# A change to a kernel

A Trainium2 kernel in raw Bass. Each change is traced through the code before it is run; then its result is given, and at the end why.

## The inputs

From the reference program:

~~~python
D_MODEL = 1024
BATCH = 1
SEQ = 1024
DEPTH = 2
CHUNK = 64
HEAD_DIM = 64
N_HEADS_A = 8
N_HEADS_B = 8
D_A = N_HEADS_A * HEAD_DIM
D_B = N_HEADS_B * HEAD_DIM
D_MIX = D_A + D_B
IN_COLS = 2 * D_A + 3 * D_B
GMLP_BLOCK = 128
ATT_LEFT_CHUNKS = 8
ATT_BAND = (ATT_LEFT_CHUNKS + 1) * CHUNK
REL_CLIP = 128
N_REL = 2 * REL_CLIP + 1
CONV_WIDTH = 31
D_CONV = D_MODEL
D_FF = ((-(-8 * D_MODEL // 3)) + 255) // 256 * 256
N_EVEN = (DEPTH + 1) // 2
N_ODD = DEPTH // 2
EPS = 1e-6
NEG_INF = -1e30
kernel_name = "hybrid_gmlp_relattn_conformerconv_encoder"
_drawn_inputs = setup_inputs
def setup_inputs(seed: int = 0) -> dict:
    key = jax.random.key(seed)
    ks = jax.random.split(key, 24)
    f32 = jnp.float32
    nrm = lambda k, shape, scale: jax.random.normal(k, shape, f32) * scale
    return {
        "x": nrm(ks[0], (BATCH, SEQ, D_MODEL), 1.0),
        "w_in": nrm(ks[1], (N_EVEN, D_MODEL, IN_COLS), D_MODEL ** -0.5),
        "w_out": nrm(ks[2], (N_EVEN, D_MIX, D_MODEL), D_MIX ** -0.5),
        "a_ln_g": 1.0 + nrm(ks[3], (N_EVEN, D_A), 0.05),
        "a_ln_b": nrm(ks[4], (N_EVEN, D_A), 0.02),
        "a_ws": nrm(ks[5], (N_EVEN, N_HEADS_A, GMLP_BLOCK, GMLP_BLOCK), GMLP_BLOCK ** -0.5),
        "a_bs": 1.0 + nrm(ks[6], (N_EVEN, N_HEADS_A, GMLP_BLOCK), 0.1),
        "b_rel": nrm(ks[7], (N_EVEN, N_HEADS_B, N_REL), 0.2),
        "c_w1": nrm(ks[8], (N_ODD, D_MODEL, 2 * D_CONV), D_MODEL ** -0.5),
        "c_b1": nrm(ks[9], (N_ODD, 2 * D_CONV), 0.02),
        "c_dw": nrm(ks[10], (N_ODD, CONV_WIDTH, D_CONV), CONV_WIDTH ** -0.5),
        "c_bdw": nrm(ks[11], (N_ODD, D_CONV), 0.02),
        "c_ln_g": 1.0 + nrm(ks[12], (N_ODD, D_CONV), 0.05),
        "c_ln_b": nrm(ks[13], (N_ODD, D_CONV), 0.02),
        "c_w2": nrm(ks[14], (N_ODD, D_CONV, D_MODEL), D_CONV ** -0.5),
        "c_b2": nrm(ks[15], (N_ODD, D_MODEL), 0.02),
        "g_mix": 1.0 + nrm(ks[16], (DEPTH, D_MODEL), 0.05),
        "g_ffn": 1.0 + nrm(ks[17], (DEPTH, D_MODEL), 0.05),
        "f_wg": nrm(ks[18], (DEPTH, D_MODEL, D_FF), D_MODEL ** -0.5),
        "f_wu": nrm(ks[19], (DEPTH, D_MODEL, D_FF), D_MODEL ** -0.5),
        "f_wd": nrm(ks[20], (DEPTH, D_FF, D_MODEL), D_FF ** -0.5),
        "g_final": 1.0 + nrm(ks[21], (D_MODEL,), 0.05),
    }
def setup_inputs(seed=0):
    import zlib
    import numpy as np
    out = dict(_drawn_inputs(seed))
    spreads = {}
    factors = {'a_ln_g': 2.973,
     'a_ln_b': 7.28,
     'b_rel': 4.524,
     'c_b1': 5.29,
     'c_bdw': 3.173,
     'c_ln_b': 6.085,
     'c_b2': 3.855,
     'c_ln_g': 2.754}
    for name, (base, spread) in spreads.items():
        noise = np.random.default_rng([zlib.crc32(name.encode()), seed]).standard_normal(out[name].shape)
        drawn = base * np.exp(spread * noise) if base else spread * noise
        out[name] = __import__('jax').numpy.asarray(drawn.astype(out[name].dtype))
    for name, factor in factors.items():
        out[name] = (out[name] * factor).astype(out[name].dtype)
    return out
~~~

## The kernel

This version passes the check below. Parts that the changes do not touch are left out, as marked.

~~~python
from contextlib import ExitStack
import concourse.bass as bass
from concourse import mybir
F32 = mybir.dt.float32
F32R = mybir.dt.float32r
ALU = mybir.AluOpType
ACT = mybir.ActivationFunctionType
AX = mybir.AxisListType
P = 128
T = 1024
D = 1024
NT = D // P
HALF = 512
HEADS = 8
HD = 64
D_FF = 2816
FT = D_FF // P
GROUPS = (8, 8, 6)
CONV_W = 31
PAD = CONV_W - 1
POOL_TAPS = (0, 8) + (10,) * (NT - 3) + (7,)
PE_TAPS = (0,) * (NT - 2) + (12, 10)
EPS = 1e-6
NEG = -1e30
QUAD = 4
PAIR = 2
BAND = 640
SKEW = 256
EXT = 384
PROBS = 4
UNITS = 16
AHEAD = 4
FILL = (4, 4, 4, 4, 4, 4, 3, 3, 2) + (0,) * 7
HALF_ENDS = (1, 3, 5, 8)
DMA_RING = 1024
SBUF_FREE = DMA_RING + 128
IN_CHUNKS = 20
PRE_CHUNKS = 14
COLS = {}
# ... lines 40 to 44 left out
N_COLS = _at
def build(nc, x, w_in, w_out, w_ws, b_bs, ln_g, ln_b, rel_ext, rel_far, per_channel, w_c1, w_c2, w_gu, w_dn, out):
    ctx = ExitStack()
    with ctx:
        K = 1024
        X0, PH, PL, RAW, WH, WL, RS, CON, ARENA = (SBUF_FREE + n for n in (
            0, 32 * K, 64 * K, 96 * K, 112 * K, 120 * K, 128 * K, 132 * K, 132 * K + 3328))
        QH, QL, TMP = ARENA, ARENA + 32 * K, ARENA + 64 * K
        def at(name, shape, offset, dt=F32):
            return nc.alloc_sbuf_tensor_at(name, shape, dt, offset=offset)
# ... lines 55 to 64 left out
        ones = at("ones", [P, P], CON + 1536)
        ident = at("ident", [P, P], CON + 2048)
        small = at("small", [P, 64], CON + 2560)
        eps = small[:, 0:1]
        far = small[:, 1:9]
        assert N_COLS * 4 <= 1536
        au = at("au", [P, 8, T], QH)
        vb_tok = at("vb_tok", [P, 8, 512], QH)
        vb = at("vb", [P, 4, T], QL)
        va_tok = at("va_tok", [P, 8, 512], QL + 16 * K)
        ws = at("ws", [P, HEADS, P], TMP)
        lng = at("lng", [P, 512], TMP + 4 * K)
        lnb = at("lnb", [P, 512], TMP + 6 * K)
        bsb = at("bsb", [P, 4, P], TMP + 8 * K)
        skew = at("skew", [P, HEADS, SKEW], TMP)
        q_fix = at("q_fix", [P, T], QL + 16 * K)
        k_fix = at("k_fix", [P, T], QL + 20 * K)
        v_fix = at("v_fix", [P, 8, P], QL + 24 * K)
        q_next = at("q_next", [P, T], QL + 28 * K)
        k_next = at("k_next", [P, T], QL + 12 * K)
        yb = at("yb", [P, 3, T], QL)
        probs_t = at("probs_t", [P, BAND], TMP + 20 * K)
        skew_fix = at("skew_fix", [P, 2, SKEW], TMP + 8 * K)
        probs = at("probs", [P, PROBS, BAND], TMP + 10 * K)
        sumsq = at("sumsq", [P, T], TMP + 10 * K)
        square = at("square", [P, T], TMP + 14 * K)
        gate = at("gate", [P, T], TMP)
        up = at("up", [P, T], TMP + 4 * K)
        act = at("act", [P, T], TMP + 18 * K)
        z_pad = [at(f"z_pad{n}", [P, T + PAD], PH + 4352 * n) for n in range(2)]
        pool_sum = [at(f"pool_sum{n}", [P, T], PH + (9 + 4 * n) * K) for n in range(2)]
        scaled = [at(f"scaled{n}", [P, T], PH + (17 + 4 * n) * K) for n in range(3)]
        diagonals = at("diagonals", [P, 8, P], TMP + 14 * K)
        y = at("y", [P, NT, T], PL)
        centred_sq = at("centred_sq", [P, NT, T], PH)
        tap_diagonals = [at("tap_diagonals0", [P, 16, P], TMP + 10 * K), at("tap_diagonals1", [P, 16, P], RAW + 8 * K)]
        silus = (gate, up, act, sumsq)
        o_fin = at("o_fin", [P, NT, T], PH)
        ps = nc.alloc_psum_tensor("ps", [P, 8, HALF], F32)
        def pair(j):
            return ps[:, 2 * j:2 * j + 2, :].rearrange("p a n -> p (a n)")
        rel_rows = nc.dram_tensor("rel_rows", (P, HEADS * EXT), F32, kind="Internal").ap()
        def sem(name):
            return nc.alloc_semaphore(name)
# ... lines 109 to 113 left out
        gemm_done, evacuated = sem("gemm_done"), sem("evacuated")
# ... lines 115 to 117 left out
        gelu_done = sem("gelu_done")
        va_turned, va_copied, vb_turned, vb_copied = sem("va_turned"), sem("va_copied"), sem("vb_turned"), sem("vb_copied")
        ln_stats, ln_var_ready, ln_root, va_step = sem("ln_stats"), sem("ln_var_ready"), sem("ln_root"), sem("va_step")
        gates_done, gates_evacuated, ya_ready = sem("gates_done"), sem("gates_evacuated"), sem("ya_ready")
        mix_hi_ready, mix_ready, mix_last_ready = sem("mix_hi_ready"), sem("mix_ready"), sem("mix_last_ready")
        qk_fixed, v_fixed, skew_fixed, yb_taken = sem("qk_fixed"), sem("v_fixed"), sem("skew_fixed"), sem("yb_taken")
        half_done, half_taken = sem("half_done"), sem("half_taken")
        scores_done, near_biased, near_ready = sem("scores_done"), sem("near_biased"), sem("near_ready")
        shift_ready, exp_done, prob_step, probs_ready = sem("shift_ready"), sem("exp_done"), sem("prob_step"), sem("probs_ready")
        probs_turned, probs_t_ready, pv_done = sem("probs_turned"), sem("probs_t_ready"), sem("pv_done")
        yb_hi_ready, skew_masked, mask_set = sem("yb_hi_ready"), sem("skew_masked"), sem("mask_set")
        silu_done, product_ready, act_hi_ready, act_ready = sem("silu_done"), sem("product_ready"), sem("act_hi_ready"), sem("act_ready")
        sigmoid_done, tap_done, z_cleared = sem("sigmoid_done"), sem("tap_done"), sem("z_cleared")
        cln_sums, cln_centred, cln_added, cln_added_pool = sem("cln_sums"), sem("cln_centred"), sem("cln_added"), sem("cln_added_pool")
        cln_scaled, cln_silu, cln_step = sem("cln_scaled"), sem("cln_silu"), sem("cln_step")
        diagonals_set, pe_taps_done = sem("diagonals_set"), sem("pe_taps_done")
        z_ready, tap_scaled, tap_folded = sem("z_ready"), sem("tap_scaled"), sem("tap_folded")
        column_sums, column_root, column_step, rows_ready = sem("column_sums"), sem("column_root"), sem("column_step"), sem("rows_ready")
        s_hi_ready, s_even_ready, s_odd_ready = sem("s_hi_ready"), sem("s_even_ready"), sem("s_odd_ready")
        out_ready, out_stored = sem("out_ready"), sem("out_stored")
        def before(n, counts):
            return sum(counts[:n]) if type(n) is int else n * counts[2] + (sum(counts[:2]) - 2 * counts[2])
        def scaled_before(n):
            return before(n, POOL_TAPS)
        def folded_before(n):
            return before(n, [max(taps - 1, 0) for taps in POOL_TAPS])
        VE_TAPS = [CONV_W - a - b for a, b in zip(POOL_TAPS, PE_TAPS)]
        def taps_before(n):
            return before(n, [taps + 1 for taps in VE_TAPS])
        def conv_pairs(body, pe_like):
            body(0)
            with pe_like.Fori(1, NT // 2 - 1) as i:
                body(i)
            body(NT // 2 - 1)
        def keys(t):
            tiles = min(t + 1, 5)
            near = min(tiles, 2) * P
            return tiles, near, tiles * P - near
        START = 1
# ... lines 157 to 175 left out
        def _(sp):
            def load_pairs(c0, first, pairs, src):
                with sp.Fori(first, pairs) as r:
                    i = sp.snap(r)
                    for j in range(PAIR):
                        sp.wait_ge(w_lo_ready, i * PAIR + (c0 + j - 1))
                        s = src(i, j)
                        sp.dma_start(raw[:, j, 0:s.shape[-1]], s).then_inc(raw_loaded[j], 16)
# ... lines 184 to 193 left out
            for hh in range(2):
                sp.dma_start(bsb[64 * hh:64 * hh + 64, :, :],
                             bass.AP(tensor=b_bs.tensor, offset=hh * P, ap=[[0, HD], [2 * P, 4], [1, P]])).then_inc(tables_loaded, 16)
            sp.dma_start(far, bass.AP(tensor=rel_far.tensor, offset=0, ap=[[0, P], [1, HEADS]])).then_inc(tables_loaded, 16)
            sp.dma_start(rel_rows, bass.AP(tensor=rel_ext.tensor, offset=0, ap=[[0, P], [1, HEADS * EXT]])).then_inc(rel_spread, 16)
# ... lines 199 to 218 left out
        def _(pool):
            pool.memset(ones[:, :], 1.0).then_inc(consts_set, 1)
            pool.memset(eps, EPS).then_inc(eps_set, 1)
            pool.memset(ident[:, :], 0.0).then_inc(ident_set, 1)
            pool.wait_ge(ident_set, 1)
# ... lines 224 to 227 left out
            def low(c, s):
                pool.wait_ge(w_hi_ready, c + 1)
                pool.tensor_tensor(w_lo[:, s, :], raw[:, s, :], w_hi[:, s, :].bitcast(F32), ALU.subtract).then_inc(w_lo_ready, 1)
            def split_low(first, last):
                with pool.Fori(first, last) as i:
                    for j in range(PAIR):
                        low(i * PAIR + j, j)
            split_low(0, (IN_CHUNKS + 2) // PAIR)
            for n in range(NT - 1):
                pool.wait_ge(mix_hi_ready, n + 1)
                y = au[:, 4 + n, :] if n < 4 else yb[:, n - 4, :]
                pool.tensor_tensor(p_lo[:, n, :], y, p_hi[:, n, :].bitcast(F32), ALU.subtract).then_inc(mix_ready, 1)
            split_low((IN_CHUNKS + 2) // PAIR, (c_conv + 6) // PAIR)
            def conv_sums(i):
# ... lines 242 to 263 left out
            for n in range(1, NT, 2):
                pool.wait_ge(s_hi_ready, n + 1)
                pool.tensor_tensor(p_lo[:, n, :], silus[n % 4][:, :], p_hi[:, n, :].bitcast(F32), ALU.subtract).then_inc(s_odd_ready, 1)
            split_low((c_conv + 18) // PAIR, chunks // PAIR)
        @block.tensor
        def _(pe):
            def product(j, k, m_hi, m_lo, tiles, bank, halves=(0, 1)):
                hi, lo = (w[:, j % 2, k * P:(k + 1) * P] for w in (w_hi, w_lo))
                for n, (w, m) in enumerate(((hi, m_hi), (hi, m_lo), (lo, m_hi))):
                    for half in halves:
                        last = pe.matmul(ps[:, bank(half), :], w, m[:, k, half * HALF:(half + 1) * HALF],
                                         start=(k == 0 and n == 0), stop=(k == tiles - 1 and n == 2))
                return last
            def chunk(c, j, m_hi, m_lo, tiles, ready=None, free=None):
                pe.wait_ge(w_lo_ready, c + 1)
                if type(c) is not int or c >= QUAD:
                    pe.wait_ge(evacuated, c - 3)
                if free is not None:
                    pe.wait_ge(*free)
                for k in range(tiles):
                    if ready is not None:
                        pe.wait_ge(*ready(k))
                    last = product(j, k, m_hi, m_lo, tiles, lambda half: 2 * j + half)
                last.then_inc(gemm_done, 1)
            def quad(c, m_hi, m_lo, tiles, ready=None, free=None, stats=None):
                after = 1 if stats == 0 else 0
                for j in range(QUAD):
                    if j == 3 and stats is not None:
                        pe.wait_ge(root_ready, stats + 1)
                    chunk(c + j, j, m_hi, m_lo, tiles, ready if j == 0 else None, free(j) if free else None)
                    if j == after and stats is not None:
                        norm_stats(stats)
            def quads(c0, n, m_hi, m_lo, tiles, ready, stats=None):
                first = 0
                if stats is not None:
                    quad(c0, m_hi, m_lo, tiles, ready, stats=stats)
                    first = 1
                with pe.Fori(first, n) as i:
                    quad(i * QUAD + c0, m_hi, m_lo, tiles, ready)
            def norm_stats(k):
                pe.wait_ge(sum_added, 9 * (k + 1))
                for half in range(2):
                    last = pe.matmul(ps[:, 6 + half, :], ones[:, :], sumsq[:, half * HALF:(half + 1) * HALF], start=True, stop=True)
                last.then_inc(stats_done, 1)
            def h_of(k):
                return lambda t: (h_ready, NT * k + t + 1)
            def sum_columns(tile):
                for b in range(8):
                    last = pe.matmul(ps[:, 6, b:b + 1], tile[:, b * P:(b + 1) * P], ones[:, 0:1], start=True, stop=True)
                last.then_inc(column_sums, 1)
            def spread(r):
                for b in range(8):
                    pe.wait_ge(column_step, r * 9 + b + 2)
                    last = pe.matmul(ps[:, 4 + b // 4, (b % 4) * P:(b % 4 + 1) * P], ones[:, :], diagonals[:, b, :], start=True, stop=True)
                last.then_inc(rows_ready, 1)
# ... lines 319 to 323 left out
            pe.wait_ge(gelu_done, 4)
            pe.wait_ge(evacuated, 8)
            for b in range(8):
                for m in range(4):
# ... lines 328 to 332 left out
            for m in range(4):
                pe.wait_ge(evacuated, 9 + m)
                for b in range(8):
                    for hh in range(2):
# ... lines 337 to 340 left out
            for j in range(2):
                chunk(12 + j, j, p_hi, p_lo, NT, free=(gates_evacuated, j + 1))
            for n, b in enumerate((4, 5, 6, 7, 0, 1, 2, 3)):
                if n == 0:
                    pe.wait_ge(gates_evacuated, 4)
                elif n >= 4:
                    pe.wait_ge(evacuated, 13 + b // 2)
                for m in range(4):
                    last = pe.transpose(ps[:, b, m * P:(m + 1) * P], vb[:, m, b * P:(b + 1) * P], ident[:, :])
                last.then_inc(vb_turned, 1)
            pe.wait_ge(mask_set, 2)
            pe.wait_ge(vb_copied, 8)
            def scores(m, u):
                t, hh = u // 2, u % 2
                rows = slice(64 * hh, 64 * hh + 64)
                tiles, near, farther = keys(t)
                k0 = (t + 1 - tiles) * P
                if type(m) is not int or m > 0:
                    if u == 0:
                        pe.wait_ge(qk_fixed, m * 4 + 2)
                    if u == 6:
                        pe.wait_ge(qk_fixed, m * 4 + 4)
                if type(m) is not int or m * UNITS + u >= 2:
                    pe.wait_ge(exp_done, m * UNITS + (u - 1) + START)
                query = q_fix[rows, t * P:(t + 1) * P]
                if farther:
                    far_at = HALF - farther
                    pe.matmul(pair(hh)[:, far_at:HALF], query, k_fix[rows, k0:k0 + farther], start=True, stop=(t < 4))
                    if t >= 4:
                        pe.matmul(pair(hh)[:, far_at:far_at + 64], mask_row[:, :], ones[0:1, 0:64], start=False, stop=True)
                pe.matmul(pair(hh)[:, HALF:HALF + near], query, k_fix[rows, k0 + farther:k0 + farther + near],
                          start=True, stop=True).then_inc(scores_done, 1)
            def turn(m, u):
                pe.wait_ge(probs_ready, m * UNITS + (u + 1))
                pe.wait_ge(probs_t_ready, START + m * UNITS + u)
                for k in range(keys(u // 2)[0]):
                    last = pe.transpose(ps[:, 4 + k // 4, (k % 4) * P:(k % 4 + 1) * P], probs[:, u % PROBS, k * P:(k + 1) * P], ident[:, :])
                last.then_inc(probs_turned, 1)
            def values(m, u, final):
                t, hh = u // 2, u % 2
                tiles = keys(t)[0]
                b0 = t + 1 - tiles
                pe.wait_ge(probs_t_ready, START + m * UNITS + (u + 1))
                if u == 0:
                    pe.wait_ge(v_fixed, m * 2 + 1)
                if u == 6:
                    pe.wait_ge(v_fixed, m * 2 + 2)
                if hh == 0 and final and t >= 1:
                    pe.wait_ge(mix_last_ready, t)
                elif hh == 0:
# ... lines 391 to 427 left out
            for layer in range(2):
                if layer == 1:
                    def conv_chunk(c, j, ready=None):
                        pe.wait_ge(w_lo_ready, c + 1)
                        pe.wait_ge(evacuated, c - 1)
                        for k in range(NT):
                            if ready is not None:
                                pe.wait_ge(*ready(k))
                            last = product(j, k, q_hi, q_lo, NT, lambda half: 2 * j + half)
                        last.then_inc(gemm_done, 1)
                    def conv_total(n, first=False, last=False):
                        pe.wait_ge(tap_done, START + taps_before(n + 1))
                        for half in range(2):
                            step = pe.matmul(ps[:, half, :], ones[:, :], y[:, n, half * HALF:(half + 1) * HALF], start=first, stop=last)
                        if last:
                            step.then_inc(cln_sums, 1)
# ... lines 444 to 448 left out
                    def conv_step(i):
                        for e in range(2):
                            n = i * 2 + e
                            peeled = type(n) is int
                            if not peeled or n + 2 < NT:
                                conv_chunk(n * 2 + (c_conv + 4), 0)
                            if not peeled or n + 2 < NT:
                                conv_chunk(n * 2 + (c_conv + 5), 1)
                    conv_pairs(conv_step, pe)
                    def conv_taps(n, into):
                        e, taps = n % 2, PE_TAPS[n]
                        pe.wait_ge(evacuated, c_conv + 2 * (NT - 1) + into + 1)
                        pe.wait_ge(z_ready, START + n + 1)
                        pe.wait_ge(diagonals_set, sum(PE_TAPS[:n + 1]))
                        for k in range(taps):
                            for half in range(2):
                                at_z = VE_TAPS[n] + k + half * HALF
                                last = pe.matmul(ps[:, 2 * into + half, :], tap_diagonals[e][:, k, :], z_pad[e][:, at_z:at_z + HALF],
                                                 start=(k == 0), stop=(k == taps - 1))
                        last.then_inc(pe_taps_done, 1)
                    conv_taps(NT - 2, 0)
                    conv_taps(NT - 1, 1)
                    pe.wait_ge(tap_done, START + taps_before(NT - 2) + 2)
                    pe.wait_ge(evacuated, c_proj)
                    for n in range(NT):
                        conv_total(n, first=n == 0, last=n == NT - 1)
# ... lines 475 to 488 left out
        def _(se):
            def apart():
                se.wait_ge(eps_set, 1)
            def split_ahead(c, j, read=None):
                s = j % PAIR
                if type(c) is int and c + 2 >= chunks:
                    return
                q = c + (2 - s)
                se.wait_ge(raw_loaded[s], q * 8 + 16)
                if type(c) is not int or c >= 0:
                    se.wait_ge(*(read or (gemm_done, c + 1)))
                se.activation(w_hi[:, s, :], raw[:, s, :], ACT.Copy).then_inc(w_hi_ready, 1)
            def quads(c0, n, work=None, tail=False):
                def body(i, c):
                    for j in range(QUAD):
                        split_ahead(c + j, j)
                        if work is not None:
                            work(i, j, c + j)
                with se.Fori(0, n - 1 if tail else n) as i:
                    body(i, i * QUAD + c0)
                if tail:
                    body(n - 1, (n - 1) * QUAD + c0)
            def prepare(k, n, gain, hi, split=True, square_too=True):
                if not square_too:
                    se.activation(hi[:, n, :], xt[:, n, :], ACT.Copy, scale=gain).then_inc(h_hi_ready, 1)
                    return
                se.wait_ge(sum_added, n + (9 * k + 1))
                if type(n) is not int:
                    apart()
                if split:
                    se.activation(hi[:, n, :], xt[:, n, :], ACT.Copy, scale=gain).then_inc(h_hi_ready, 1)
                se.activation(square[:, :], xt[:, n, :], ACT.Square).then_inc(squared, 1)
            def root_of_columns(r):
                se.wait_ge(column_sums, r + 1)
                se.activation(small[:, 32:40], ps[:, 6, 0:8], ACT.Sqrt, bias=eps, scale=1.0 / D).then_inc(column_root, 1)
            def root(k):
                se.wait_ge(stats_done, k + 1)
                se.activation(rstd[:, :], pair(3), ACT.Sqrt, bias=eps, scale=1.0 / D).then_inc(root_ready, 1)
            def gain(name, n):
                return chan[:, bass.ds(n + COLS[name], 1)]
            se.sem_inc(exp_done, START)
            se.sem_inc(probs_t_ready, START)
            split_ahead(-2, 0)
            se.wait_ge(chan_loaded, 16)
            for n in range(NT):
                se.wait_ge(x_loaded[n], 16)
                prepare(0, n, gain("g_mix", n), p_hi, square_too=False)
                if n == 3:
                    split_ahead(-1, 1)
# ... lines 538 to 547 left out
            def gelu(i, j, c):
                se.wait_ge(evacuated, c + 1)
                tile = au[:, i * QUAD + j, :]
                apart()
                se.activation(tile, tile, ACT.Gelu_apprx_tanh).then_inc(gelu_done, 1)
# ... lines 553 to 571 left out
            def exps(m, u):
                tiles, near, farther = keys(u // 2)
                s = 40 + 8 * (u % 2)
                se.wait_ge(probs_turned, m * UNITS + (u + 1))
                se.wait_ge(shift_ready, m * UNITS + (u + 1))
                se.activation(probs[:, u % PROBS, 0:tiles * P], pair(u % 2)[:, HALF - farther:HALF + near], ACT.Exp,
                              bias=small[:, s + 2:s + 3], accum_out=small[:, s + 3:s + 4]).then_inc(exp_done, 1)
            def copy_turned(m, u):
                n = keys(u // 2)[0] * P
                se.wait_ge(probs_turned, m * UNITS + (u + 1 + PROBS))
                se.wait_ge(pv_done, START + m * UNITS + u)
                se.activation(probs_t[:, 0:n], pair(2)[:, 0:n], ACT.Copy).then_inc(probs_t_ready, 1)
            def y_high(t):
                se.wait_ge(pv_done, START + 3 * UNITS + (2 * t + 2))
                se.activation(p_hi[:, 7, t * P:(t + 1) * P], ps[:, 6, 0:P], ACT.Copy).then_inc(yb_hi_ready, 1)
# ... lines 587 to 612 left out
            heads(3, True)
            def down(k, name, hi):
                def work(i, j, c):
                    se.wait_ge(evacuated, c + 1)
                    n = i * QUAD + j
                    prepare(k, n, gain(name, n + (8 if name == "g_mix" or k == 3 else 0)), hi, split=k < 4)
                return work
            quads(c_out, 2, down(1, "g_ffn", q_hi))
            for layer in range(2):
                if layer == 1:
                    root(2)
                    def sigmoid(n):
                        se.wait_ge(evacuated, n * 2 + (c_conv + 2))
                        se.wait_ge(z_ready, START + n)
                        if type(n) is not int:
                            apart()
                        se.activation(act[:, :], up[:, :], ACT.Sigmoid, bias=gain("c_b1", n + 8)).then_inc(sigmoid_done, 1)
# ... lines 630 to 689 left out
                for n, (c_up, c_dn, g, f0) in enumerate(ffn_at[layer]):
                    base = FT * layer + f0
                    def inner(i, j, c):
                        f = i * 2 + (base + j // 2)
                        if j % 2 == 0:
                            se.wait_ge(evacuated, c + 1)
                            se.wait_ge(product_ready, START + f)
                            se.activation(act[:, :], gate[:, :], ACT.Silu).then_inc(silu_done, 1)
                        else:
                            se.wait_ge(product_ready, START + f + 1)
                            apart()
                            se.activation(p_hi[:, i * 2 + j // 2, :], up[:, :], ACT.Copy).then_inc(act_hi_ready, 1)
# ... lines 702 to 707 left out
        def _(ve):
            def evacuate(c, j, dst, factor=None):
                ve.wait_ge(gemm_done, c + 1)
                if factor is None:
                    ve.tensor_tensor(dst, pair(j), rstd[:, :], ALU.mult).then_inc(evacuated, 1)
                else:
                    ve.scalar_tensor_tensor(out=dst, in0=pair(j), scalar=factor, in1=rstd[:, :], op0=ALU.mult, op1=ALU.mult
                                            ).then_inc(evacuated, 1)
            def quads(c0, n, work):
                with ve.Fori(0, n) as i:
                    for j in range(QUAD):
                        work(i, j, i * QUAD + (c0 + j))
            def clear_sum(k):
                if k:
                    ve.wait_ge(stats_done, k)
                ve.memset(sumsq[:, :], 0.0).then_inc(sum_added, 1)
            def low_part(k, n, gain, hi, lo):
                ve.wait_ge(h_hi_ready, n + (NT * k + 1))
                ve.scalar_tensor_tensor(out=lo[:, n, :], in0=xt[:, n, :], scalar=gain, in1=hi[:, n, :].bitcast(F32),
                                        op0=ALU.mult, op1=ALU.subtract).then_inc(h_ready, 1)
            def add_square(k, n):
                ve.wait_ge(squared, n + (NT * k + 1))
                ve.wait_ge(sum_added, n + (9 * k + 1))
                added = rstd if k == 0 and n % 2 else square
                ve.tensor_tensor(sumsq[:, :], sumsq[:, :], added[:, :], ALU.add).then_inc(sum_added, 1)
            def invert(k):
                ve.wait_ge(root_ready, k + 1)
                ve.reciprocal(rstd[:, :], rstd[:, :]).then_inc(rstd_ready, 1)
                ve.wait_ge(rstd_ready, k + 1)
            def invert_columns(r):
                ve.wait_ge(column_root, r + 1)
                ve.reciprocal(small[:, 32:40], small[:, 32:40]).then_inc(column_step, 1)
                ve.wait_ge(column_step, r * 9 + 1)
                for b in range(8):
                    ve.tensor_scalar(diagonals[:, b, :], ident[:, :], small[:, 32 + b:33 + b], None, ALU.mult).then_inc(column_step, 1)
                ve.wait_ge(rows_ready, r + 1)
            def gain(name, n):
                return chan[:, bass.ds(n + COLS[name], 1)]
            for counted in (product_ready, act_ready, tap_done, z_ready):
                ve.sem_inc(counted, START)
            ve.sem_inc(yb_taken, START)
            ve.sem_inc(half_taken, START)
            ve.sem_inc(qk_fixed, 4)
            clear_sum(0)
            ve.wait_ge(chan_loaded, 16)
            for n in range(NT):
                ve.wait_ge(x_loaded[n], 16)
                low_part(0, n, gain("g_mix", n), p_hi, p_lo)
            for n in range(NT):
                add_square(0, n)
            ve.wait_ge(tables_loaded, 16 * 6)
            ve.memset(ws[64:P, :, 0:64], 0.0).then_inc(ws_masked, 1)
            invert(0)
            quads(0, 2, lambda i, j, c: evacuate(c, j, au[:, i * QUAD + j, :]))
            for b in range(8):
                ve.wait_ge(va_copied, b + 1)
                ve.bn_stats(square[:, 6 * b:6 * b + 6], va_tok[:, b, :]).then_inc(ln_stats, 1)
            ve.wait_ge(ln_stats, 8)
            for b in range(8):
                ve.bn_aggr(small[:, 16 + 2 * b:18 + 2 * b], square[:, 6 * b:6 * b + 6]).then_inc(ln_stats, 1)
            ve.wait_ge(ln_root, 1)
            ve.reciprocal(small[:, 32:40], small[:, 32:40]).then_inc(ln_var_ready, 1)
            ve.wait_ge(ln_var_ready, 1)
            ve.wait_ge(ln_stats, 16)
            for b in range(8):
                ve.tensor_scalar(va_tok[:, b, :], va_tok[:, b, :], small[:, 16 + 2 * b:17 + 2 * b], small[:, 32 + b:33 + b],
                                 ALU.subtract, ALU.mult).then_inc(va_step, 1)
            ve.wait_ge(va_step, 8)
            for b in range(8):
                ve.tensor_tensor(va_tok[:, b, :], va_tok[:, b, :], lng[:, :], ALU.mult).then_inc(va_step, 1)
            ve.wait_ge(va_step, 16)
            for b in range(8):
                ve.tensor_tensor(va_tok[:, b, :], va_tok[:, b, :], lnb[:, :], ALU.add).then_inc(va_step, 1)
            for j in range(QUAD):
                evacuate(8 + j, j, vb[:, j, :])
            for m in range(4):
                buf = (square, sumsq)[m % 2]
                ve.wait_ge(gates_done, m + 1)
                ve.tensor_tensor(buf[:, :].rearrange("p (b i) -> p b i", i=P), pair(m).rearrange("p (b i) -> p b i", i=P),
                                 bass.AP(tensor=bsb[:, m, :].tensor, offset=bsb[:, m, :].offset,
                                         ap=[list(bsb[:, m, :].ap[0]), [0, 8], [1, P]]), ALU.add).then_inc(gates_evacuated, 1)
                ve.wait_ge(gates_evacuated, m + 1)
                ve.wait_ge(gelu_done, 8)
                ve.tensor_tensor(au[:, 4 + m, :], buf[:, :], au[:, 4 + m, :], ALU.mult).then_inc(ya_ready, 1)
            evacuate(12, 0, q_fix[:, :], float(HD) ** -0.5)
            ve.wait_ge(skew_loaded, 16)
            ve.memset(skew[0:64, :, SKEW - 64:SKEW], NEG).then_inc(skew_masked, 1)
            ve.wait_ge(skew_masked, 1)
            ve.tensor_tensor(skew[:, :, :], skew[:, :, :], bass.AP(tensor=far.tensor, offset=far.offset,
                             ap=[list(far.ap[0]), [1, HEADS], [0, SKEW]]), ALU.subtract).then_inc(skew_masked, 1)
            ve.wait_ge(skew_masked, 2)
            ve.wait_ge(gates_evacuated, 4)
            ve.tensor_copy(skew_fix[:, :, :], skew[:, 0:2, :]).then_inc(skew_fixed, 1)
            evacuate(13, 1, k_fix[:, :])
            ve.wait_ge(skew_fixed, 1)
            def maxima(m, u):
                t, hh = u // 2, u % 2
                tiles, near, farther = keys(t)
                s = 40 + 8 * (u % 2)
                ve.wait_ge(scores_done, m * UNITS + (u + 1))
                scored = pair(hh)[:, HALF:HALF + near]
                biases = skew_fix[:, hh, SKEW - near:SKEW]
                if farther:
                    ve.tensor_reduce(small[:, s:s + 1], pair(hh)[:, HALF - farther:HALF], AX.X, ALU.max)
                    ve.tensor_tensor_reduce(scored, scored, biases, 1.0, NEG, ALU.add, ALU.max, small[:, s + 1:s + 2]
                                            ).then_inc(near_ready, 1)
                else:
                    ve.tensor_tensor(scored, scored, biases, ALU.add).then_inc(near_biased, 1)
                    ve.wait_ge(near_biased, m * 4 + (u + 1))
                    ve.tensor_reduce(small[:, s + 1:s + 2], scored, AX.X, ALU.max).then_inc(near_ready, 1)
            def shift(m, u):
                s = 40 + 8 * (u % 2)
                ve.wait_ge(near_ready, m * UNITS + (u + 1))
                if u >= 4:
                    ve.tensor_scalar(small[:, s + 2:s + 3], small[:, s:s + 1], small[:, s + 1:s + 2], -1.0, ALU.max, ALU.mult
                                     ).then_inc(shift_ready, 1)
                else:
                    ve.tensor_scalar(small[:, s + 2:s + 3], small[:, s + 1:s + 2], -1.0, None, ALU.mult).then_inc(shift_ready, 1)
            def invert_sum(m, u):
                s = 40 + 8 * (u % 2)
                ve.wait_ge(exp_done, START + m * UNITS + (u + 1))
                ve.reciprocal(small[:, s + 4:s + 5], small[:, s + 3:s + 4]).then_inc(prob_step, 1)
            def normalise(m, u):
                s = 40 + 8 * (u % 2)
                n = keys(u // 2)[0] * P
                ve.wait_ge(prob_step, m * UNITS + (u + 1))
                ve.tensor_scalar(probs[:, u % PROBS, 0:n], probs[:, u % PROBS, 0:n], small[:, s + 4:s + 5], None, ALU.mult
                                 ).then_inc(probs_ready, 1)
            def softmax(m, u, more=True):
                at_m, at_u = (m, u) if u < UNITS else (m + 1, u - UNITS)
                before = (m, u - 1) if u - 1 < UNITS else (m + 1, u - 1 - UNITS)
                if more:
                    maxima(at_m, at_u)
                if u >= 1:
                    invert_sum(*before)
                if more:
                    shift(at_m, at_u)
                if u >= 1:
                    normalise(*before)
            def copy_v(m, first, last):
                ve.tensor_copy(v_fix[:, first:last, :], vb_tok[:, first:last, bass.ds(m * P, P)] if type(m) is not int else
                               vb_tok[:, first:last, m * P:(m + 1) * P]).then_inc(v_fixed, 1)
            def heads(m, final):
                for s in range(UNITS):
                    u = s + AHEAD
                    if s % 2:
                        t = s // 2
                        cols = slice(t * P, (t + 1) * P)
                        if final:
                            ve.wait_ge(yb_hi_ready, t + 1)
                            ve.tensor_tensor(p_lo[:, 7, cols], ps[:, 6, 0:P], p_hi[:, 7, cols].bitcast(F32), ALU.subtract
                                             ).then_inc(mix_last_ready, 1)
                        else:
                            ve.wait_ge(pv_done, START + m * UNITS + (s + 1))
                            ve.tensor_scalar(yb[:, m, cols], ps[:, 6, 0:P], 1.0, None, ALU.mult).then_inc(yb_taken, 1)
                    if not final and s in HALF_ENDS:
                        n = HALF_ENDS.index(s)
                        cols = slice(n % 2 * HALF, (n % 2 + 1) * HALF)
                        ve.wait_ge(half_done, m * 4 + (n + 1))
                        if n == 0:
                            ve.wait_ge(qk_fixed, m * 4 + 4)
                        if n < 2:
                            ve.scalar_tensor_tensor(out=q_next[:, cols], in0=ps[:, 7, :], scalar=float(HD) ** -0.5, in1=rstd[:, cols],
                                                    op0=ALU.mult, op1=ALU.mult).then_inc(half_taken, 1)
                        else:
                            ve.tensor_tensor(k_next[:, cols], ps[:, 7, :], rstd[:, cols], ALU.mult).then_inc(half_taken, 1)
                    if u <= UNITS or not final:
                        softmax(m, u, not final or u < UNITS)
                    if final:
                        continue
                    if s == 10:
                        ve.wait_ge(half_taken, START + m * 4 + 4)
                        ve.wait_ge(scores_done, m * UNITS + 14)
                        ve.tensor_copy(q_fix[:, 0:7 * P], q_next[:, 0:7 * P]).then_inc(qk_fixed, 1)
                        ve.tensor_copy(k_fix[:, 0:3 * P], k_next[:, 0:3 * P]).then_inc(qk_fixed, 1)
                    if s == 11:
                        ve.wait_ge(scores_done, m * UNITS + 16)
                        ve.tensor_copy(q_fix[:, 7 * P:T], q_next[:, 7 * P:T]).then_inc(qk_fixed, 1)
                        ve.tensor_copy(k_fix[:, 3 * P:T], k_next[:, 3 * P:T]).then_inc(qk_fixed, 1)
                        ve.wait_ge(near_ready, m * UNITS + 16)
                        ve.tensor_copy(skew_fix[:, :, :], skew[:, bass.ds(m * 2 + 2, 2), :]).then_inc(skew_fixed, 1)
                        ve.wait_ge(skew_fixed, m + 2)
                    if s == 14:
                        ve.wait_ge(pv_done, START + m * UNITS + 14)
                        copy_v(m + 1, 0, 3)
                    if s == 15:
                        ve.wait_ge(pv_done, START + m * UNITS + 16)
                        copy_v(m + 1, 3, 8)
            for u in range(AHEAD):
                softmax(0, u)
                if u == 1:
                    ve.wait_ge(vb_copied, 8)
                    copy_v(0, 0, 3)
                    copy_v(0, 3, 8)
            with ve.Fori(0, 3) as m:
                heads(m, False)
            heads(3, True)
            def down(k, name, bias=None):
                def work(i, j, c):
                    n = i * QUAD + j
                    ve.wait_ge(gemm_done, c + 1)
                    if bias is None:
                        ve.tensor_tensor(xt[:, n, :], pair(j), xt[:, n, :], ALU.add).then_inc(evacuated, 1)
                    else:
                        ve.scalar_tensor_tensor(out=xt[:, n, :], in0=pair(j), scalar=gain(bias, n), in1=xt[:, n, :],
                                                op0=ALU.add, op1=ALU.add).then_inc(evacuated, 1)
                    if k is not None:
                        ve.wait_ge(evacuated, c + 1)
                        if k < 4:
                            low_part(k, n, gain(name, n + (8 if name == "g_mix" or k == 3 else 0)), q_hi, q_lo)
# ... lines 918 to 922 left out
            for layer in range(2):
                if layer == 1:
# ... lines 925 to 928 left out
                    def make_z(n, parity):
                        ve.wait_ge(sigmoid_done, n + 1)
                        ve.scalar_tensor_tensor(out=z_pad[parity][:, PAD:PAD + T], in0=gate[:, :], scalar=gain("c_b1", n), in1=act[:, :],
                                                op0=ALU.add, op1=ALU.mult).then_inc(z_ready, 1)
                    def take(n, j, again=True):
                        if j == 0 and (type(n) is not int or n > 0):
                            ve.wait_ge(z_ready, START + n)
                        evacuate(n * 2 + (c_conv + j), j, (gate, up)[j][:, :])
# ... lines 937 to 939 left out
                    def conv_step(i):
                        for e in range(2):
# ... lines 942 to 953 left out
                            for k in range(taps):
                                weight = chan[:, bass.ds(n * CONV_W + (COLS["c_dw"] + k), 1)]
                                total, taken = sums[k % 2], z[:, k:k + T]
                                ve.wait_ge(tap_done, done + max(k - 1, 0))
                                if k == 0:
                                    ve.wait_ge(z_ready, START + n + 1)
# ... lines 960 to 975 left out
                                if k in ahead:
                                    ahead[k]()
                            ve.wait_ge(tap_done, done + taps)
                            ve.tensor_tensor(y[:, n, :], sums[0], y[:, n, :], ALU.add).then_inc(tap_done, 1)
                            if not peeled or n + 2 < NT:
                                ve.wait_ge(tap_done, done + taps)
                                make_z(n + 2, e)
                    conv_pairs(conv_step, ve)
# ... lines 984 to 987 left out
                    for n, (into, tile) in enumerate(((4, 5), (6, 7), (4, 6), (4, 0))):
                        ve.wait_ge(cln_step, max(tile, into) + 1)
                        if n >= 2:
                            ve.wait_ge(cln_added, n)
# ... lines 992 to 996 left out
                    def conv_low(n):
                        ve.wait_ge(s_hi_ready, n + 1)
                        ve.tensor_tensor(p_lo[:, n, :], silus[n % 4][:, :], p_hi[:, n, :].bitcast(F32), ALU.subtract).then_inc(s_even_ready, 1)
                    for n in range(NT):
                        if n >= 3 and n % 2:
# ... lines 1002 to 1004 left out
                        elif n >= 4:
                            ve.wait_ge(s_even_ready, (n - 4) // 2 + 1)
                        ve.tensor_tensor(silus[n % 4][:, :], y[:, n, :], pair(2), ALU.mult).then_inc(cln_scaled, 1)
                    conv_low(NT - 2)
                    ve.wait_ge(s_odd_ready, NT // 2)
# ... lines 1010 to 1014 left out
                for n, (c_up, c_dn, g, f0) in enumerate(ffn_at[layer]):
                    base = FT * layer + f0
                    def inner(i, j, c):
# ... lines 1018 to 1023 left out
                        ve.wait_ge(silu_done, f + 1)
                        ve.wait_ge(evacuated, c + 1)
                        ve.tensor_tensor(up[:, :], up[:, :], act[:, :], ALU.mult).then_inc(product_ready, 1)
                        ve.wait_ge(act_hi_ready, f + 1)
                        k = i * 2 + j // 2
                        ve.tensor_tensor(p_lo[:, k, :], up[:, :], p_hi[:, k, :].bitcast(F32), ALU.subtract).then_inc(act_ready, 1)
                    quads(c_up, 2 * g // QUAD, inner)
                    last = n == len(GROUPS) - 1
# ... lines 1032 to 1036 left out
def kernel(x, w_in, w_out, a_ln_g, a_ln_b, a_ws, a_bs, b_rel, c_w1, c_b1, c_dw, c_bdw, c_ln_g, c_ln_b, c_w2, c_b2,
# ... lines 1038 to 1042 left out
    def by_chunk(w):
        w = np.asarray(w)
        k, n = w.shape
        return w.reshape(k // P, P, n // P, P).transpose(2, 1, 0, 3).reshape(n // P, P, k)
    def by_partition(v):
        v = np.asarray(v)
        return v.reshape(-1, P).T
# ... lines 1050 to 1073 left out
    args = {k: nc.dram_tensor(f"in_{k}", v.shape, mb.dt.from_np(v.dtype), kind="ExternalInput").ap() for k, v in arrays.items()}
    args["out"] = nc.dram_tensor("out", (NT, P, T), mb.dt.float32, kind="ExternalOutput").ap()
# ... lines 1076 to 1079 left out
~~~

## The check

Each version is built for the chip and then run in the instruction-level simulator with its race detector on. The run must end, and the outputs must be finite and agree with the reference within bounds. A version can fail by a data race, a semaphore race, a deadlock, NaN or inf, wrong values, a read of memory that it has not written, or a refusal by the build. The simulator fills memory that was never written with NaN and refuses most reads of bytes that still belong to an earlier tile. The race detector takes semaphore waits and drains, with what follows from them, as order. Queue order serves between TensorE's matmuls and transposes, except in the row-tile case below; on another engine it does not order a compute instruction's write after an earlier compute instruction's read, whatever the distance. It also counts as data races, when nothing orders them, two engines on one PSUM bank and 32-partition quadrant, reads included; two matmuls from different row tiles of one tiling mode into one bank and quadrant; and two Pool instructions in which different Q7 cores both read or both write the same 16 partitions, the cores being counted from each operand's start partition. A wait on an engine's compute instruction covers its earlier compute instructions. Most reads of SBUF or PSUM bytes last written under another tensor's name are refused, padding included.

## Change 1, to the kernel above

~~~diff
--- before.py
+++ after.py
@@ -77,8 +77,10 @@
         lnb = at("lnb", [P, 512], TMP + 6 * K)
         bsb = at("bsb", [P, 4, P], TMP + 8 * K)
         skew = at("skew", [P, HEADS, SKEW], TMP)
-        q_fix = at("q_fix", [P, T], QL + 16 * K)
-        k_fix = at("k_fix", [P, T], QL + 20 * K)
+        q_fix_hi = at("q_fix_hi", [P, T], QL + 16 * K, F32R)
+        k_fix_hi = at("k_fix_hi", [P, T], QL + 20 * K, F32R)
+        q_fix_lo = at("q_fix_lo", [P, T], RAW + 8 * K, F32R)
+        k_fix_lo = at("k_fix_lo", [P, T], RAW + 12 * K, F32R)
         v_fix = at("v_fix", [P, 8, P], QL + 24 * K)
         q_next = at("q_next", [P, T], QL + 28 * K)
         k_next = at("k_next", [P, T], QL + 12 * K)
@@ -132,6 +134,7 @@
         cln_scaled, cln_silu, cln_step = sem("cln_scaled"), sem("cln_silu"), sem("cln_step")
         diagonals_set, pe_taps_done = sem("diagonals_set"), sem("pe_taps_done")
         z_ready, tap_scaled, tap_folded = sem("z_ready"), sem("tap_scaled"), sem("tap_folded")
+        table_loaded = sem("table_loaded")
         column_sums, column_root, column_step, rows_ready = sem("column_sums"), sem("column_root"), sem("column_step"), sem("rows_ready")
         s_hi_ready, s_even_ready, s_odd_ready = sem("s_hi_ready"), sem("s_even_ready"), sem("s_odd_ready")
         out_ready, out_stored = sem("out_ready"), sem("out_stored")
@@ -355,21 +358,23 @@
                 rows = slice(64 * hh, 64 * hh + 64)
                 tiles, near, farther = keys(t)
                 k0 = (t + 1 - tiles) * P
-                if type(m) is not int or m > 0:
-                    if u == 0:
-                        pe.wait_ge(qk_fixed, m * 4 + 2)
-                    if u == 6:
-                        pe.wait_ge(qk_fixed, m * 4 + 4)
+                if u == 0:
+                    pe.wait_ge(qk_fixed, m * 8 + 4)
+                if u == 6:
+                    pe.wait_ge(qk_fixed, m * 8 + 8)
                 if type(m) is not int or m * UNITS + u >= 2:
                     pe.wait_ge(exp_done, m * UNITS + (u - 1) + START)
-                query = q_fix[rows, t * P:(t + 1) * P]
+                def score(into, at_key, n, done):
+                    passes = ((q_fix_hi, k_fix_hi), (q_fix_hi, k_fix_lo), (q_fix_lo, k_fix_hi))
+                    for p, (q, k) in enumerate(passes):
+                        last = pe.matmul(into, q[rows, t * P:(t + 1) * P], k[rows, at_key:at_key + n], start=(p == 0), stop=(p == 2 and done))
+                    return last
                 if farther:
                     far_at = HALF - farther
-                    pe.matmul(pair(hh)[:, far_at:HALF], query, k_fix[rows, k0:k0 + farther], start=True, stop=(t < 4))
+                    score(pair(hh)[:, far_at:HALF], k0, farther, t < 4)
                     if t >= 4:
                         pe.matmul(pair(hh)[:, far_at:far_at + 64], mask_row[:, :], ones[0:1, 0:64], start=False, stop=True)
-                pe.matmul(pair(hh)[:, HALF:HALF + near], query, k_fix[rows, k0 + farther:k0 + farther + near],
-                          start=True, stop=True).then_inc(scores_done, 1)
+                score(pair(hh)[:, HALF:HALF + near], k0 + farther, near, True).then_inc(scores_done, 1)
             def turn(m, u):
                 pe.wait_ge(probs_ready, m * UNITS + (u + 1))
                 pe.wait_ge(probs_t_ready, START + m * UNITS + u)
@@ -519,6 +524,7 @@
                     se.activation(hi[:, n, :], xt[:, n, :], ACT.Copy, scale=gain).then_inc(h_hi_ready, 1)
                 se.activation(square[:, :], xt[:, n, :], ACT.Square).then_inc(squared, 1)
             def root_of_columns(r):
+                se.activation(small[:, 10:11], eps, ACT.Sqrt).then_inc(table_loaded, 1)
                 se.wait_ge(column_sums, r + 1)
                 se.activation(small[:, 32:40], ps[:, 6, 0:8], ACT.Sqrt, bias=eps, scale=1.0 / D).then_inc(column_root, 1)
             def root(k):
@@ -747,7 +753,6 @@
                 ve.sem_inc(counted, START)
             ve.sem_inc(yb_taken, START)
             ve.sem_inc(half_taken, START)
-            ve.sem_inc(qk_fixed, 4)
             clear_sum(0)
             ve.wait_ge(chan_loaded, 16)
             for n in range(NT):
@@ -789,7 +794,7 @@
                 ve.wait_ge(gates_evacuated, m + 1)
                 ve.wait_ge(gelu_done, 8)
                 ve.tensor_tensor(au[:, 4 + m, :], buf[:, :], au[:, 4 + m, :], ALU.mult).then_inc(ya_ready, 1)
-            evacuate(12, 0, q_fix[:, :], float(HD) ** -0.5)
+            evacuate(12, 0, q_next[:, :], float(HD) ** -0.5)
             ve.wait_ge(skew_loaded, 16)
             ve.memset(skew[0:64, :, SKEW - 64:SKEW], NEG).then_inc(skew_masked, 1)
             ve.wait_ge(skew_masked, 1)
@@ -798,7 +803,18 @@
             ve.wait_ge(skew_masked, 2)
             ve.wait_ge(gates_evacuated, 4)
             ve.tensor_copy(skew_fix[:, :, :], skew[:, 0:2, :]).then_inc(skew_fixed, 1)
-            evacuate(13, 1, k_fix[:, :])
+            def split_qk(columns, before=0):
+                pairs = ((q_fix_hi, q_fix_lo, q_next, columns[0]), (k_fix_hi, k_fix_lo, k_next, columns[1]))
+                for hi, _, whole, (a, b) in pairs:
+                    ve.tensor_copy(hi[:, a:b], whole[:, a:b]).then_inc(qk_fixed, 1)
+                for n, (hi, lo, whole, (a, b)) in enumerate(pairs):
+                    ve.wait_ge(qk_fixed, before + (n + 1))
+                    ve.tensor_tensor(lo[:, a:b], whole[:, a:b], hi[:, a:b].bitcast(F32), ALU.subtract).then_inc(qk_fixed, 1)
+            FIRST, REST = ((0, 7 * P), (0, 3 * P)), ((7 * P, T), (3 * P, T))
+            evacuate(13, 1, k_next[:, :])
+            ve.wait_ge(evacuated, 14)
+            split_qk(FIRST)
+            split_qk(REST, 4)
             ve.wait_ge(skew_fixed, 1)
             def maxima(m, u):
                 t, hh = u // 2, u % 2
@@ -865,7 +881,7 @@
                         cols = slice(n % 2 * HALF, (n % 2 + 1) * HALF)
                         ve.wait_ge(half_done, m * 4 + (n + 1))
                         if n == 0:
-                            ve.wait_ge(qk_fixed, m * 4 + 4)
+                            ve.wait_ge(qk_fixed, m * 8 + 8)
                         if n < 2:
                             ve.scalar_tensor_tensor(out=q_next[:, cols], in0=ps[:, 7, :], scalar=float(HD) ** -0.5, in1=rstd[:, cols],
                                                     op0=ALU.mult, op1=ALU.mult).then_inc(half_taken, 1)
@@ -878,12 +894,10 @@
                     if s == 10:
                         ve.wait_ge(half_taken, START + m * 4 + 4)
                         ve.wait_ge(scores_done, m * UNITS + 14)
-                        ve.tensor_copy(q_fix[:, 0:7 * P], q_next[:, 0:7 * P]).then_inc(qk_fixed, 1)
-                        ve.tensor_copy(k_fix[:, 0:3 * P], k_next[:, 0:3 * P]).then_inc(qk_fixed, 1)
+                        split_qk(FIRST, m * 8 + 8)
                     if s == 11:
                         ve.wait_ge(scores_done, m * UNITS + 16)
-                        ve.tensor_copy(q_fix[:, 7 * P:T], q_next[:, 7 * P:T]).then_inc(qk_fixed, 1)
-                        ve.tensor_copy(k_fix[:, 3 * P:T], k_next[:, 3 * P:T]).then_inc(qk_fixed, 1)
+                        split_qk(REST, m * 8 + 12)
                         ve.wait_ge(near_ready, m * UNITS + 16)
                         ve.tensor_copy(skew_fix[:, :, :], skew[:, bass.ds(m * 2 + 2, 2), :]).then_inc(skew_fixed, 1)
                         ve.wait_ge(skew_fixed, m + 2)
~~~

### Trace

1. The hunks, in order.
   - Tensors: `q_fix`/`k_fix` become F32R `q_fix_hi`/`k_fix_hi` at QL+16K and QL+20K. `q_fix_lo`/`k_fix_lo` are new at RAW+8K and RAW+12K.
   - New semaphore `table_loaded`.
   - `scores`: the waits on `qk_fixed` become `m * 8 + 4` and `m * 8 + 8`, for m = 0 too. Each product becomes three F32R passes into `pair(hh)`.
   - `root_of_columns`: an extra Sqrt of `eps` into `small[:, 10:11]`.
   - `ve.sem_inc(qk_fixed, 4)` is removed.
   - `evacuate(12, ...)` now writes `q_next` (QL+28K).
   - `split_qk` is new; `evacuate(13, ...)` now writes `k_next` (QL+12K); a wait on `evacuated` 14 and two splits follow.
   - `heads`: the wait becomes `m * 8 + 8`; the copies at s = 10 and s = 11 become `split_qk`.

2. Do the new low tensors hit anything? `raw` is indexed `raw[:, j, 0:s.shape[-1]]` with j below 2. A chunk of 1024 fp32 is 4 KiB, so 8 KiB in all, if the tensor is the expected size; its declaration is left out. `q_fix_lo` fills RAW+8K to 12K and `k_fix_lo` 12K to 16K, where WH begins. The printed sharer is `tap_diagonals[1]` at RAW+8K, 16 * 128 * 4 = 8 KiB, used by the second layer's convolution; its writer is left out. The writers of the low parts are the subtracts in `split_qk`, under their own names.

3. Semaphore counts of `qk_fixed`. The first `split_qk(FIRST)` copies to 1 and 2, waits for 1, subtracts to 3, waits for 2, subtracts to 4. `split_qk(REST, 4)` reaches 8. For m = 0, `scores` at u = 0 wants 4 and at u = 6 wants 8. In `heads`, m = 0: `before` 8 gives 12 and `before` 12 gives 16; m = 1 wants 12 and 16. The last trip, m = 2, ends at 32, and m = 3 wants 28 and 32. All increments come from VectorE, and the removed 4 preloads are matched by the removed m > 0 condition. The count is consistent.

4. Could the splits overwrite operands still in use? At s = 10 the wait is `scores_done` m * 16 + 14, so units 0 to 13 have finished; FIRST covers q columns of tiles 0 to 6 and k tiles 0 to 2. Units 14 and 15 use t = 7, whose band starts at k0 = 3 * P, so k columns from 384 up and q columns from 896 up. These ranges are disjoint. At s = 11 the wait is for 16 units. `q_next` is refilled after `qk_fixed` m * 8 + 8, which covers the earlier reads. That part holds.

5. The three passes. For t = 7 the far product is `pair(hh)[:, 128:512]`, in bank 2hh, and the near one is columns 512 to 768, in bank 2hh+1. The first pass of each has `start`, and the others accumulate; the mask matmul then adds with `start=False`. The PSUM page of the Trainium skill says a first matmul clears its own bank only, so the near group does not disturb the far group. The two row tiles (hh = 0 and 1) keep separate banks. The operands are F32R written by VectorE as F32R, the form that `p_hi`/`p_lo` already take. Nothing here fails.

6. The extra Sqrt reads `eps`, a column that Pool writes before `eps_set`, which ScalarE waits for in `apart()`. It writes column 10, outside `far` (1 to 8), 16 to 31, 32 to 39 and 40 to 52. No printed line reads it, and nothing waits on `table_loaded`. sqrt(1e-6) is finite. Harmless as printed.

7. Where does the first `q_next` write land? QL+28K to 32K is the tail of `va_tok` (QL+16K to 32K, rows b = 6 and 7). Its last readers are the gate matmuls. VectorE has waited for `gates_done` up to 4 before `evacuate(12, 0, q_next[:, :], ...)`, so they are complete. The high tensors lie in `va_tok` too, under the same wait.

8. Where does the first `k_next` write land? `k_next` is at QL+12K, 4 KiB. `vb = at("vb", [P, 4, T], QL)` covers QL to QL+16K, so `vb[:, 3, :]` is exactly QL+12K to QL+16K. In the earlier version the first K went to QL+20K, and `k_next` was first written inside `heads`, where PE had already passed `vb_copied` 8. Is `vb` still live at `evacuate(13, 1, k_next[:, :])`?

9. On PE, after chunks 12 and 13, the loop over b = 4, 5, 6, 7, 0, 1, 2, 3 issues `pe.transpose(ps[:, b, m * P:(m + 1) * P], vb[:, m, b * P:(b + 1) * P], ident[:, :])` for m = 0 to 3. Every b reads `vb[:, 3, ...]`. All of these transposes are issued after chunk 13, whose last matmul raises `gemm_done` to 14.
   On VectorE, `evacuate(13, ...)` waits only for `gemm_done` 14, then writes all of `k_next`. Before it stand `skew_loaded`, `skew_masked` and `gates_evacuated` 4; none of these is raised by the transposes. `vb_turned` and `vb_copied` are not awaited until the softmax prologue, where `ve.wait_ge(vb_copied, 8)` comes later.

10. Does anything on PE's side order the reads before the write? For b = 4 to 7 PE waits for `gates_evacuated` 4, raised before `evacuate(12)`; no edge leads from those transposes to the VectorE write. They and the write are unordered both ways: VectorE write against TensorE read of QL+12K to QL+16K. The overview page of the Trainium skill says engines synchronise only through semaphores, so this is a data race on any schedule.
    For b = 0 and 1 the wait is `evacuated` 13, from `evacuate(12)`; these are unordered with the write as well. For b = 2 and 3 the wait is `13 + b // 2` = 14, which is `evacuate(13)` itself. These reads must follow the overwriting, so `vb[:, 3, 256:512]` then holds K under the name `k_next`. The V values of the fourth head pair would be destroyed, and the read is also one the simulator refuses.

11. Which is met first? The b = 4 transposes start straight after chunk 13, as `gemm_done` 14 releases VectorE, whose skew work is short beside chunk 13's 48 matmuls. So the unordered pair meets at b = 4, six transposed blocks before b = 2. If the write gets ahead, the b = 4 read is both unordered and stale; if the read gets ahead, the write is the racing access.

12. Weighing. The counts, the passes and the splits hold. The early K buffer does not: `k_next` aliases the live `vb[:, 3, :]`. The unordered access is present on every schedule and comes before the ordered stale read at b = 2. The forecast is a data race between `evacuate(13, 1, k_next[:, :])` and the `vb` transposes.

Verdict before the run: it fails with a data race (chance of passing: 3 in 100).

### Result

The version failed with a data race.

~~~text
RaceCondition: Single-core race (core 0)
WRITE(k_next_77) without proper synchronization with prior op READ(vb_64) which is PE instruction #774, but this WRITE is only synchronized with PE instructions through #770.
Prior Instruction I-1816 :  PE Matmult out=[dt.float32@ps_set+2432:[[4096, 128], [1, 128]]] in=[dt.float32@ident_60_set:[[128, 128], [1, 128]], dt.float32@vb_64_set+3584:[[4096, 128], [1, 128]]] start_tensor_calc=True stop_tensor_calc=True is_transpose=True tile_size=(128, 128) tile_position=(0, 0)  update:S[vb_turned]++1
Current Instruction I-9303 : DVE TensorTensor wait:S[gemm_done]>=14 out=[dt.float32@k_next_77_set:[[1024, 128], [1, 1024]]] in=[dt.float32@ps_set+1024:[[4096, 128], [1, 1024]], dt.float32@rstd_57_set:[[1024, 128], [1, 1024]]] op=AluOpType.mult  update:S[evacuated]++1
~~~

## Trying a fix

Steps 8 to 10 found this: `WRITE(k_next_77)`, waiting on `gemm_done` 14, meets `READ(vb_64)` by PE #774 at `vb[:, 3, ...]`. Awaiting `vb_turned` 8 would deadlock, since b = 2 and 3 need `evacuated` 14. The first K needs another buffer; `square` is idle after `ya_ready`.

~~~diff
--- before.py
+++ after.py
@@ -804,6 +804,6 @@
             ve.wait_ge(gates_evacuated, 4)
             ve.tensor_copy(skew_fix[:, :, :], skew[:, 0:2, :]).then_inc(skew_fixed, 1)
-            def split_qk(columns, before=0):
-                pairs = ((q_fix_hi, q_fix_lo, q_next, columns[0]), (k_fix_hi, k_fix_lo, k_next, columns[1]))
+            def split_qk(columns, before=0, key=k_next):
+                pairs = ((q_fix_hi, q_fix_lo, q_next, columns[0]), (k_fix_hi, k_fix_lo, key, columns[1]))
                 for hi, _, whole, (a, b) in pairs:
                     ve.tensor_copy(hi[:, a:b], whole[:, a:b]).then_inc(qk_fixed, 1)
@@ -812,8 +812,9 @@
                     ve.tensor_tensor(lo[:, a:b], whole[:, a:b], hi[:, a:b].bitcast(F32), ALU.subtract).then_inc(qk_fixed, 1)
             FIRST, REST = ((0, 7 * P), (0, 3 * P)), ((7 * P, T), (3 * P, T))
-            evacuate(13, 1, k_next[:, :])
+            ve.wait_ge(ya_ready, 4)
+            evacuate(13, 1, square[:, :])
             ve.wait_ge(evacuated, 14)
-            split_qk(FIRST)
-            split_qk(REST, 4)
+            split_qk(FIRST, 0, square)
+            split_qk(REST, 4, square)
             ve.wait_ge(skew_fixed, 1)
             def maxima(m, u):
~~~

`square` fills TMP+14K to 18K, clear of `vb`, `skew` and `skew_fix`. The `ya_ready` wait orders its last gate read before the new write, and `shift_ready` orders the splits before ScalarE writes `probs` over it. Counts of `qk_fixed` stay; `k_next` is first written in `heads`, after the transposes. The remaining risk is a second fault in left-out lines: another user of RAW+8K to 16K, of `square`, or of column 10 of `small`. A pass is likelier than not. Chance of passing: 77 in 100.

The patched version passed the check.

The run confirms that no race or deadlock is left in the simulator; the patched version was not run on a chip. The patch cures the fault: the first K no longer touches `vb`, and the change's three passes stay. The `ya_ready` wait adds no order: `square` is last read by the multiply at m = 2, and the earlier `ve.wait_ge(gates_evacuated, 4)` waits for the m = 3 add, which VectorE issues after that multiply. The new buffer alone removes the fault; no run left the wait out. The forecast's doubt about left-out lines did not come true there.

## Why change 1 failed

The rule that decides the case comes from the check's text: between engines only waits and drains, with what follows from them, are order. A wait on an engine's compute instruction covers its earlier compute instructions, not those issued after it.

A chip would be harmed: by the code, b = 2 and 3 wait for `evacuated` 14, the K write itself, and would transpose K as V (not run).

Before, the first K went to `k_fix`, and `k_next` was written only in `heads`, after `vb_copied` 8.

The trace in hindsight. The verdict before the run was right. Steps 8 to 10 decided it, and the message shows the pair in the first block, b = 4, as step 11 placed it. Step 11's "short beside chunk 13's 48 matmuls" is a guess about time that the verdict did not need; 8 * 3 * 2 = 48 is right. Step 2 rested on left-out lines for `raw` and the writer of `tap_diagonals`; the pass of the patched version, which keeps the low tensors there, settles that doubt for the simulator. The second fault named, the b = 2 and 3 reads of K, was not met in the failing run, and the patched version lacks it.

To carry over. When a change adds or moves a write to a reused buffer, list the tensors on those bytes and check that the write is ordered after their last reads, including reads issued after the instruction whose semaphore the writer awaits.
